# A change to a kernel

A Trainium2 kernel in Tile for eight cores. Each change is traced through the code before it is run; then its result is given, and at the end why.

## The inputs

From the reference program:

~~~python
D_MODEL = 1024
BATCH = 1
SEQ = 512
DEPTH = 2
MEM_LEN = 256
D_MIX = D_MODEL
GLA_WIDTH = 3 * D_MIX // 8
GLA_HEADS = 4
GLA_DV = GLA_WIDTH // GLA_HEADS
GLA_DK = GLA_DV // 2
GLA_RANK = 16
GLA_TAU = 16.0
GLA_CHUNK = 64
DSA_WIDTH = 3 * D_MIX // 8
DSA_DH = 64
DSA_HEADS = DSA_WIDTH // DSA_DH
IDX_HEADS = 8
IDX_DIM = 64
TOPK_MAX = 256
Q_BLOCK = 128
CONV_CH = D_MIX - GLA_WIDTH - DSA_WIDTH
CONV_WIDTH = 31
NUM_BUCKETS = 32
MAX_DISTANCE = 128
X_HEADS = 4
X_DH = 64
N_GROUPS = 4
EXPERTS_PER_GROUP = 4
N_EXPERTS = N_GROUPS * EXPERTS_PER_GROUP
TOPK_EXPERTS = 2
D_EXPERT = 512
NORM_EPS = 1e-6
IN_SIZES = (GLA_HEADS * GLA_DK, GLA_HEADS * GLA_DK, GLA_WIDTH, GLA_RANK, GLA_WIDTH,
            DSA_WIDTH, DSA_WIDTH, DSA_WIDTH, IDX_HEADS * IDX_DIM, IDX_DIM, IDX_HEADS,
            2 * CONV_CH)
D_IN = sum(IN_SIZES)
kernel_name = "hybrid_gla_dsa_conformer_hmoe"
~~~

The reference program's inputs, by name, type and shape, before any split over the cores:

~~~text
x: bfloat16 [1, 512, 1024]
mem: bfloat16 [1, 256, 1024]
rel_bias: bfloat16 [32, 6]
norm_mix: bfloat16 [2, 1024]
w_in: bfloat16 [2, 1024, 3416]
gla_wa2: bfloat16 [2, 16, 192]
gla_ba: bfloat16 [2, 192]
gla_onorm: bfloat16 [2, 96]
dsa_qnorm: bfloat16 [2, 64]
dsa_knorm: bfloat16 [2, 64]
conv_w: bfloat16 [2, 31, 256]
conv_b: bfloat16 [2, 256]
conv_ln_g: bfloat16 [2, 256]
conv_ln_b: bfloat16 [2, 256]
w_out: bfloat16 [2, 1024, 1024]
norm_x: bfloat16 [2, 1024]
norm_mem: bfloat16 [2, 1024]
w_cq: bfloat16 [2, 1024, 256]
w_ckv: bfloat16 [2, 1024, 512]
x_qnorm: bfloat16 [2, 64]
x_knorm: bfloat16 [2, 64]
w_co: bfloat16 [2, 256, 1024]
norm_ffn: bfloat16 [2, 1024]
w_rg: bfloat16 [2, 1024, 4]
b_rg: bfloat16 [2, 4]
w_re: bfloat16 [2, 1024, 16]
b_re: bfloat16 [2, 16]
w_gate: bfloat16 [2, 16, 1024, 512]
w_up: bfloat16 [2, 16, 1024, 512]
w_down: bfloat16 [2, 16, 512, 1024]
~~~

## The kernel

This version passes the check below. Parts that the changes do not touch are left out, as marked.

~~~python
import math
import ml_dtypes
import numpy as np
import concourse.bass as bass
from concourse import mybir
DT = mybir.dt
F = mybir.ActivationFunctionType
A = mybir.AluOpType
AX = mybir.AxisListType
ALL = [list(range(8))]
EPS = 1e-6
NEG = -1.0e30
# ... lines 13 to 51 left out
def kernel(tc, ins, outs):
    nc = tc.nc
    V, S, P, T = nc.vector, nc.scalar, nc.gpsimd, nc.tensor
    f32, bf, f16 = DT.float32, DT.bfloat16, DT.float16
    ET = mybir.EngineType
    out = outs[0]
    cols, cdata = _consts()
    NC = cdata.shape[1]
# ... lines 60 to 65 left out
    cm = np.zeros((8, 128, 256), np.float32)
    for c in range(8):
        t = 64 * c + np.arange(64)
        for hf in range(2):
# ... lines 70 to 76 stand in the diff
        def sb(shape, dtype, tag, bufs=1):
            return pool.tile(shape, dtype, name=tag, tag=tag, bufs=bufs)
        def tmp(shape, dtype=f32):
            n = 1
            for v in shape[1:]:
                n *= v
            n *= 4 if dtype == f32 else 2
            for lim, bufs in ((512, 8), (1024, 7), (2048, 8)):
                if n <= lim:
                    return pool.tile(shape, dtype, name="t%d" % lim, tag="t%d" % lim, bufs=bufs)
            raise ValueError(n)
        def ps(dtype=f32, n=512):
            return psp.tile([128, n], dtype, name="psb", tag="psb", bufs=8)
        def after(d, i):
            if i is not None:
                tc.add_manual_dep(d.ins, i.ins.name, mybir.DependencyInfo(mybir.DependencyClass.Sync, mybir.DependencyReason.DATA), reason="keep bulk loads behind exchanges")
        LNEXP = "natural_log_exp_and_others"
        S.preload_act_table_set(LNEXP)
        pid_sp = nc.sync.partition_id()
        pid_p = nc.gpsimd.partition_id()
        xr = tmp([64, 1024], bf)
        nc.sync.dma_start(out=xr[:], in_=ins["x"][0])
# ... lines 99 to 102 left out
        cwrow = tmp([128, 128], bf)
        V.memset(cwrow[:], 0.0)
        r = 0
        rowof = {}
        for nm in ("norm_mix", "norm_x", "norm_mem", "norm_ffn"):
# ... lines 108 to 113 stand in the diff
            r += 4
        P.dma_start(out=prow[r:r + 2, 0:96], in_=ins["gla_onorm"][:, :])
        rowof["gla_onorm"] = r
        r += 2
        for nm in ("dsa_qnorm", "dsa_knorm", "x_qnorm", "x_knorm"):
            P.dma_start(out=prow[r:r + 2, 0:64], in_=ins[nm][:, :])
            P.dma_start(out=prow[r:r + 2, 64:128], in_=ins[nm][:, :])
            rowof[nm] = r
            r += 2
# ... lines 123 to 129 stand in the diff
            W["wA2"] = sb([128, 8, 584], bf, "wA2")
            nc.sync.dma_start(out=W["wA2"][:], in_=w[:, :, 2320:2904])
            W["wa2"] = sb([16, 192], bf, "wa2")
            nc.sync.dma_start(out=W["wa2"][:], in_=ins["gla_wa2"][l])
        def load_win_b(l):
            w = ins["w_in"][l].rearrange("(k p) n -> p k n", p=128)
# ... lines 136 to 138 left out
        def load_win_c(l, i):
            w = ins["w_in"][l].rearrange("(k p) n -> p k n", p=128)
# ... lines 141 to 145 left out
        def load_rest(l, i):
            W["wo"] = sb([128, 9, 1024], bf, "wo")
            after(nc.sync.dma_start(out=W["wo"][0:96, 0:4, :], in_=ins["w_out"][l, 0:384].rearrange("(g p) n -> p g n", p=96)), i)
            after(nc.sync.dma_start(out=W["wo"][:, 4:9, :], in_=ins["w_out"][l, 384:1024].rearrange("(g p) n -> p g n", p=128)), i)
            wq_ = sb([128, 4096], bf, "wD")
            W["wcq"] = wq_[:, 0:2048].rearrange("p (k n) -> p k n", k=8)
            after(nc.sync.dma_start(out=W["wcq"], in_=ins["w_cq"][l].rearrange("(k p) n -> p k n", p=128)), i)
            W["wco"] = wq_[:, 2048:4096].rearrange("p (k n) -> p k n", k=2)
            after(nc.sync.dma_start(out=W["wco"], in_=ins["w_co"][l].rearrange("(k p) n -> p k n", p=128)), i)
            W["wr"] = sb([128, 8, 20], bf, "wr")
            after(nc.sync.dma_start(out=W["wr"][:, :, 0:4], in_=ins["w_rg"][l].rearrange("(k p) n -> p k n", p=128)), i)
            after(nc.sync.dma_start(out=W["wr"][:, :, 4:20], in_=ins["w_re"][l].rearrange("(k p) n -> p k n", p=128)), i)
            W["br"] = sb([64, 20], bf, "br")
            after(nc.sync.dma_start(out=W["br"][:, 0:4], in_=ins["b_rg"][l].partition_broadcast(64)), i)
            after(nc.sync.dma_start(out=W["br"][:, 4:20], in_=ins["b_re"][l].partition_broadcast(64)), i)
        def load_exp(l, i):
            W["wg"] = sb([128, 2, 8, 512], bf, "wg")
            W["wu"] = sb([128, 2, 8, 512], bf, "wu")
            W["wd"] = sb([128, 2, 4, 1024], bf, "wd")
            for e in range(2):
                after(nc.sync.dma_start(out=W["wg"][:, e], in_=ins["w_gate"][l, e].rearrange("(k p) n -> p k n", p=128)), i)
            for e in range(2):
                after(nc.sync.dma_start(out=W["wu"][:, e], in_=ins["w_up"][l, e].rearrange("(k p) n -> p k n", p=128)), i)
            for e in range(2):
                after(nc.sync.dma_start(out=W["wd"][:, e], in_=ins["w_down"][l, e].rearrange("(k p) n -> p k n", p=128)), i)
        load_win_a(0)
# ... lines 172 to 185 stand in the diff
        S.dma_start(out=ohb[:], in_=ohdram[:, :])
        memr = sb([128, 2, 1024], bf, "wd")
        nc.sync.dma_start(out=memr[:], in_=ins["mem"][0].rearrange("(b p) n -> p b n", p=128))
        eps = sb([128, 1], f32, "eps")
        V.memset(eps[:], EPS)
        ones = sb([128, 128], f32, "ones")
        V.memset(ones[:], 1.0)
# ... lines 193 to 205 left out
        ebf, e0bf, e1bf, jbf = CB("eye"), CB("e0"), CB("e1"), CB("ja")
        e16 = sb([128, 128], f16, "e16")
        S.copy(e16[:], ebf)
        d0 = sb([64, 512], bf, "d0")
        P.memset(d0[:], 1.0)
        P.memset(d0[:].rearrange("p (a b) -> p a b", b=64)[:, :, 0:1], 0.0)
        d8 = sb([64, 16], f32, "d8")
        P.memset(d8[:], 1.0)
        P.memset(d8[:].rearrange("p (a b) -> p a b", b=8)[:, :, 0:1], 0.0)
        iota = sb([64, 128], f16, "iota")
        P.iota(iota[:], pattern=[[1, 128]], base=0, channel_multiplier=0, allow_small_or_imprecise_dtypes=True)
        p_ = ps(bf, 1024)
        for k in range(8):
            T.transpose(p_[:, k * 64:(k + 1) * 64], xr[:, k * 128:(k + 1) * 128], ebf[0:64, 0:64])
# ... lines 220 to 240 stand in the diff
            rs = tmp(shape)
            S.activation(rs[:], ln[:], F.Exp, scale=-0.5)
            return rs
        def rms_stat(x, Tn, tag):
            sq = tmp([128, 8, Tn]) if Tn == 64 else sb([128, 8, Tn], f32, "vall")
            V.tensor_tensor(sq[:, 0:4], x[:, 0:4], x[:, 0:4], A.mult)
            S.activation(sq[:, 4:8], x[:, 4:8], F.Square)
            pt = tmp([128, 2, Tn])
            q_ = ps()
            for i in range(2):
# ... lines 251 to 259 stand in the diff
            for i in range(2):
                ks = slice(i * 4, i * 4 + 4)
                bc = rs[:].unsqueeze(1).to_broadcast([128, 4, 64])
                if n == 1:
                    V.tensor_tensor(hl[:, 0, ks], xg[:, ks], bc, A.mult)
                    continue
                V.tensor_tensor(h[:, ks], xg[:, ks], bc, A.mult)
                S.copy(hl[:, 0, ks], h[:, ks])
            for i in range(2 if n == 2 else 0):
                ks = slice(i * 4, i * 4 + 4)
                V.tensor_tensor(hl[:, 1, ks], h[:, ks], hl[:, 0, ks], A.subtract)
            return hl
        def acc(dst, pairs):
            n = len(pairs)
            for i, (a, b) in enumerate(pairs):
                T.matmul(dst, lhsT=a, rhs=b, start=(i == 0), stop=(i == n - 1))
        def zT(dst, wf, h):
            acc(dst, [(wf(k), h[:, q, k, :]) for q in range(h.shape[1]) for k in range(8)])
        def zW(dst, w, c0, M, h):
            zT(dst, lambda k: w[:, k, c0:c0 + M], h)
        def zR(dst, w, c0, N, h):
            acc(dst, [(h[:, q, k, :], w[:, k, c0:c0 + N]) for q in range(h.shape[1]) for k in range(8)])
        def head_norm(pa, n, tag):
            sq = tmp([128, n])
            S.activation(sq[:], pa, F.Square)
            q_ = ps()
            T.matmul(q_[:, 0:n], lhsT=blk[:], rhs=sq[:], start=True, stop=True)
            rs = rstd_of(q_[:, 0:n], 64, [128, n], tag + "h")
# ... lines 288 to 335 stand in the diff
                for kk in range(2):
                    p_ = ps(bf, 1024)
# ... lines 338 to 344 stand in the diff
                    sq = tmp([128, 128])
                    S.activation(sq[:], mT[:, k, b * 128:(b + 1) * 128], F.Square)
# ... lines 347 to 354 stand in the diff
            mw = sb([128, 2, 4096], bf, "wd")
            wkv = mw[:, 1].rearrange("p (k n) -> p k n", k=8)
            nc.sync.dma_start(out=wkv, in_=ins["w_ckv"][l].rearrange("(k p) n -> p k n", p=128))
            g = G("norm_mem", l, 8)
            if n == 2:
                mh = mw[:, 0].rearrange("p (q k t) -> p q k t", q=2, k=8)
            else:
                mh = mw[:, 0, 0:2048].bitcast(f16).rearrange("p (q k t) -> p q k t", q=1, k=8)
# ... lines 363 to 371 stand in the diff
            kn = head_norm(pk[:, :], 512, "mk")
            km = sb([128, 2, 512], bf, "km%d" % l)
            put([km[:, 0, :], km[:, 1, :]], kn[:], G("x_knorm", l))
            pv = ps()
            for b in range(2):
                acc(pv[:, b * 256:(b + 1) * 256], [(mh[:, q, k, b * 128:(b + 1) * 128], wkv[:, k, 256:512]) for k in range(8) for q in range(n)])
            vm = sb([128, n, 512], hd, "vm%d" % l)
# ... lines 379 to 393 stand in the diff
            with tc.collective(replica_groups=ALL, shared_outs=[ikall[:]], sems=1) as cc:
                (s0,) = cc.sems
                n0 = cc.remote_dma_broadcast_einops(ikall[:], iks[:].rearrange("p a b -> p (a b)"), remote_sem=s0, repeat="R p f -> S p R f")
                cc.wait_inc(s0, n0, acquire=[ikall[:]])
            piq = ps()
            for m in range(4):
                zW(piq[:, m * 64:(m + 1) * 64], wA2, m * 128, 128, hl)
            iq = iqbd[:] if n == 2 else iqbd[:].bitcast(f16)
            for hf in range(2):
                rs_ = slice(hf * 64, hf * 64 + 64)
                put([iq[rs_, q, :, rs_] for q in range(n)], piq[rs_, 0:256].rearrange("p (m t) -> p m t", m=4))
            piw = ps()
            zR(piw[0:64, 0:8], wA2, 576, 8, hl)
# ... lines 407 to 412 stand in the diff
            plr = ps()
            zW(plr[0:16, 0:64], wC, 768, 16, hl)
            lr = tmp([16, 64], f32)
            V.tensor_copy(lr[:], plr[0:16, 0:64])
            wa2 = tmp([16, 192])
            P.tensor_copy(wa2[:], W["wa2"][:])
            pa = ps()
            for g in range(4):
                T.matmul(pa[0:48, g * 64:(g + 1) * 64], lhsT=wa2[:, g * 48:(g + 1) * 48], rhs=lr[:], start=True, stop=True)
            za = tmp([48, 4, 64], f32)
            V.tensor_tensor(za[:], pa[0:48, 0:256].rearrange("p (g t) -> p g t", g=4),
                            G("gla_ba", l, 4, 48).unsqueeze(2).to_broadcast([48, 4, 64]), A.add)
            ab = tmp([48, 4, 64], f32)
            S.activation(ab[:], za[:], F.Abs)
            S.activation(ab[:], ab[:], F.Exp, scale=-1.0)
            S.activation(ab[:], ab[:], F.Ln, bias=1.0)
            V.scalar_tensor_tensor(za[:], za[:], 0.0, ab[:], A.min, A.subtract)
            pgv = ps()
            zR(pgv[0:64, 0:384], wC, 384, 384, hl)
            gsend = sb([64, 8, 288], f32, "gsend")
            P.memset(gsend[32:64, :, 0:192], 0.0)
            for rep in range(2):
# ... lines 435 to 442 stand in the diff
                n0 = cc.remote_dma_broadcast_einops(grecv[:], gsend[:], remote_sem=s0, rearrange="R p S f -> S p R f")
                cc.wait_inc(s0, n0, acquire=[grecv[:]])
            sacc = tmp([128, 512], f32)
            ik_ = ikall[:].rearrange("p r (a t) -> p a r t", a=n)
            for m in range(4):
                p_ = ps()
                pv3 = p_[:, :].rearrange("p (r t) -> p r t", r=8)
                acc(pv3, [(iq[:, a, m, :], ik_[:, b]) for a in range(n) for b in range(n) if a + b < 2])
                rl = tmp([128, 512], f32)
                S.activation(rl[:], p_[:, :], F.Relu)
                if m == 0:
                    V.tensor_scalar(sacc[:], rl[:], iw[:, 0:1], None, A.mult)
                else:
                    V.scalar_tensor_tensor(sacc[:], rl[:], iw[:, m:m + 1], sacc[:], A.mult, A.add)
            p_ = ps()
# ... lines 458 to 465 stand in the diff
                zW(pk[:, m * 64:(m + 1) * 64], wAB, m * 128, 128, hl)
            kn = head_norm(pk[:, 0:192], 192, "k")
            put([ksend[:, q].rearrange("p a b -> p (a b)") for q in range(2)], kn[:], G("dsa_knorm", l))
            vsend = sb([64, n, 384], hd, "vsend")
# ... lines 470 to 475 stand in the diff
            sg = tmp([128, 128], f32)
            sigmoid(sg[:], pc[:, 128:256], [128, 128])
            hb = sb([128, 2, 94], f32, "hb")
# ... lines 479 to 495 stand in the diff
            qn = head_norm(pq[:, 0:192], 192, "q")
# ... lines 497 to 515 stand in the diff
            S.activation(ep[:], bm[:], F.Exp)
            en = tmp([48, 8, 64], f32)
# ... lines 518 to 523 stand in the diff
            qh = tmp([48, 7, 64], f32)
            P.tensor_tensor(qh[:], ep[:, 1:8, :], dd[:].unsqueeze(2).to_broadcast([48, 7, 64]), A.mult)
            p_ = ps()
            for c in range(8):
# ... lines 528 to 533 stand in the diff
            kt = tmp([64, 7, 48], f32)
            S.copy(kt[:].rearrange("p a b -> p (a b)"), p_[0:64, 0:336])
            yy = sb([48, 7, 96], f32, "yy")
            px = [ps(), ps()]
            for c in range(7):
                T.matmul(px[c // 4][0:48, (c % 4) * 96:(c % 4) * 96 + 96], lhsT=kt[:, c, :], rhs=gv[:, c, :], start=True, stop=True)
# ... lines 540 to 545 stand in the diff
                if c > 0:
                    pr_.append((yy[:, c - 1, :], qh[:, c - 1, :]))
                acc(po[0:96, c * 64:(c + 1) * 64], pr_)
            osend = tmp([96, 8, 64], f32)
            S.copy(osend[:].rearrange("p a b -> p (a b)"), po[0:96, :])
            orecv = sb([96, 8, 64], f32, "orecv")
            with tc.collective(replica_groups=ALL, shared_outs=[orecv[:]], sems=1) as cc:
                (s0,) = cc.sems
# ... lines 554 to 611 stand in the diff
            S.copy(t1[:, 0:64], p_[:, 64:128])
            V.tensor_copy(t1[:, 64:128], p_[:, 0:64])
            p_ = ps()
            T.transpose(p_[:, 0:128], t1[:], C("anti"))
            cnd = tmp([128, 129], f32)
            V.tensor_tensor(cnd[:, 0:127], top[:, 0:127], p_[:, 1:128], A.min)
            V.tensor_copy(cnd[:, 127:128], top[:, 127:128])
            V.tensor_copy(cnd[:, 128:129], p_[:, 0:1])
            thr = sb([128, 1], f32, "thr")
            V.tensor_reduce(thr[:], cnd[:], AX.X, A.max)
# ... lines 622 to 630 stand in the diff
                p_ = ps()
                p3 = p_[:, :].rearrange("p (r t) -> p r t", r=8)
                T.matmul(p3, lhsT=qbd[:, 0, m, :], rhs=kv_[:, 0, m], start=True, stop=False)
                T.matmul(p3, lhsT=qbd[:, 1, m, :], rhs=kv_[:, 0, m], start=False, stop=False)
                T.matmul(p3, lhsT=qbd[:, 0, m, :], rhs=kv_[:, 1, m], start=False, stop=False)
                T.matmul(p_[:, :], lhsT=ebf, rhs=bias[:, m, :], start=False, stop=False)
                pls.append(p_)
            for m in range(3):
                p_ = pls[m]
                T.matmul(p_[:, 0:256], lhsT=e0bf, rhs=ngm[:], start=False, stop=False)
                T.matmul(p_[:, 256:512], lhsT=e1bf, rhs=ngm[:], start=False, stop=True)
# ... lines 642 to 645 left out
                S.activation(pe[:], p_[:, :], F.Exp, bias=mx[:], accum_out=sm[:])
# ... lines 647 to 650 left out
                for r_ in range(8):
                    T.transpose(pt_[0:64, r_ * 128:(r_ + 1) * 128], pn[:, r_ * 64:(r_ + 1) * 64], e16[:])
                pT_ = tmp([64, 8, 128], f16)
                S.copy(pT_[:, 0:4].rearrange("p a b -> p (a b)"), pt_[0:64, 0:512])
                V.tensor_copy(pT_[:, 4:8].rearrange("p a b -> p (a b)"), pt_[0:64, 512:1024])
                acc(po[:, m * 128:(m + 1) * 128], [(vall[:, r_, q * 384 + m * 128:q * 384 + (m + 1) * 128], pT_[:, r_, :]) for r_ in range(8) for q in range(n)])
            po3 = po[:, 0:384].rearrange("p (m t) -> p m t", m=3)
# ... lines 658 to 663 stand in the diff
            for m in range(8):
                pairs = []
                for k in (7, 8, 0, 1, 2, 3, 4, 5, 6):
                    np_ = 96 if k < 4 else 128
                    for q in range(n):
                        pairs.append((wo[0:np_, k, m * 128:(m + 1) * 128], mix[0:np_, q, k, :]))
                acc(p_[:, m * 64:(m + 1) * 64], pairs)
            x1 = sb([128, 8, 64], f32, "xT", 2)
            V.tensor_tensor(x1[:].rearrange("p a b -> p (a b)"), p_[:, :], xT[:].rearrange("p a b -> p (a b)"), A.add)
            km, vm = KM[l]
            hl = rms_h(x1, G("norm_x", l, 8), n)
            pq = ps()
            for m in range(2):
                zW(pq[:, m * 64:(m + 1) * 64], W["wcq"], m * 128, 128, hl)
# ... lines 678 to 712 left out
            x2 = sb([128, 8, 64], f32, "xT", 2)
            V.tensor_tensor(x2[:].rearrange("p a b -> p (a b)"), p_[:, :], x1[:].rearrange("p a b -> p (a b)"), A.add)
            hl = rms_h(x2, G("norm_ffn", l, 8), 2)
# ... lines 716 to 746 left out
            with tc.collective(replica_groups=ALL, shared_outs=[hall[0][:], hall[1][:], gg[:]], sems=3) as cc:
                s1 = cc.sems[2]
                for i in range(2):
                    n0 = cc.remote_dma_broadcast_einops(hall[i][:], hrow[:, i * 512:(i + 1) * 512], remote_sem=cc.sems[i], repeat="R p f -> S p R f")
                    cc.wait_inc(cc.sems[i], n0, acquire=[hall[i][:]])
                n1 = cc.remote_dma_broadcast_einops(gg[:], ee[:].rearrange("p (s f) -> p s f", s=8), remote_sem=s1, rearrange="R p S f -> S p R f")
                cc.wait_inc(s1, n1, acquire=[gg[:]])
# ... lines 754 to 772 left out
            wg, wu, wd = W["wg"], W["wu"], W["wd"]
            mo = sb([128, 3, 2048], bf, "vall")
# ... lines 775 to 777 left out
            yT = sb([128, 8, 512], bf, "gsend")
            def moe_pass(i):
# ... lines 780 to 795 left out
                hg = sb([128, 8, 256], bf, "he")
                for kk in range(4):
                    dst = hg[:, kk * 2:kk * 2 + 2, :].rearrange("p a b -> p (a b)")
# ... lines 799 to 805 left out
                he = tmp([128, 2, 4, 128], bf)
                for e in range(2):
# ... lines 808 to 812 left out
                    sl = tmp([128, 512], f32)
# ... lines 814 to 830 left out
                for m in range(8):
                    p_ = ps()
                    acc(p_[:, :], [(ysb[:, e, m * 128:(m + 1) * 128], pgt[:, e, :]) for e in range(2)])
                    if i > 0:
                        V.tensor_tensor(yT[:, m, :], yT[:, m, :], p_[:, :], A.add)
                    elif m % 2 == 0:
                        S.copy(yT[:, m, :], p_[:, :])
# ... lines 838 to 842 left out
                    moe_pass(i)
            yr = sb([128, 2, 8, 4, 64], bf, "kall")
            with tc.collective(replica_groups=ALL, shared_outs=[yr[:]], sems=2) as cc:
# ... lines 846 to 851 stand in the diff
                for r_ in range(8):
                    T.matmul(p_[:, 0:256], lhsT=ebf, rhs=yr[:, i, r_].rearrange("p m t -> p (m t)"), start=(r_ == 0), stop=(r_ == 7))
                xad = V.tensor_tensor(xT[:, i * 4:i * 4 + 4].rearrange("p a b -> p (a b)"), p_[:, 0:256], x2[:, i * 4:i * 4 + 4].rearrange("p a b -> p (a b)"), A.add)
# ... lines 855 to 857 left out
        oall = sb([64, 2, 8, 512], bf, "wu")
        for i in range(2):
            p_ = ps()
            for k in range(4):
                T.transpose(p_[0:64, k * 128:(k + 1) * 128], xT[:, i * 4 + k, :], C("eye"))
            V.tensor_copy(ob[:, i * 512:(i + 1) * 512], p_[0:64, :])
        with tc.collective(replica_groups=ALL, shared_outs=[oall[:]], sems=2) as cc:
            for i in range(2):
                n0 = cc.remote_dma_broadcast_einops(oall[:, i], ob[:, i * 512:(i + 1) * 512], remote_sem=cc.sems[i], repeat="R p f -> S p R f")
                cc.wait_inc(cc.sems[i], n0, acquire=[oall[:, i]])
        for i in range(2):
            nc.sync.dma_start(out=out[0].rearrange("(r p) n -> p r n", p=64)[:, :, i * 512:(i + 1) * 512], in_=oall[:, i])
~~~

## The check

Each version is built for the chip and then run in the instruction-level simulator with its race detector on. The run must end, and the outputs must be finite and agree with the reference within bounds. A version can fail by a data race, a semaphore race, a deadlock, NaN or inf, wrong values, a read of memory that it has not written, or a refusal by the build. The simulator fills memory that was never written with NaN and refuses most reads of bytes that still belong to an earlier tile. Tile gives a tile its slot at its first write; tiles of one tag take their slots in the order in which the code first writes them, while other ready work may be reordered; a deadlock over slots is found when the kernel is built.

## Change 1, to the kernel above

~~~diff
--- before.py
+++ after.py
@@ -70,7 +70,7 @@
             s = hf * 256 + np.arange(256)
             cm[c, hf * 64:(hf + 1) * 64] = np.where(s[None, :] <= t[:, None], -s[None, :] * 1e-30, NEG)
     cmdram = nc.inline_tensor(cm, name="kcausal")
-    toep = nc.dram_tensor("toep", [6, 1024], f32)
+    toep = nc.dram_tensor("toep", [6, 1024], bf)
     pool = tc.tile_pool(name="sb", bufs=1)
     psp = tc.psum_pool(name="ps", bufs=8)
     with pool as pool, psp as psp:
@@ -108,6 +108,7 @@
             S.dma_start(out=prow[r:r + 16, :], in_=ins[nm].rearrange("l (k p) -> (l k) p", p=128))
             rowof[nm] = r
             r += 16
+        P.dma_start(out=cwrow[0:124, :], in_=ins["conv_w"].rearrange("l j (c p) -> (l j c) p", p=128))
         for nm in ("conv_b", "conv_ln_g", "conv_ln_b"):
             P.dma_start(out=prow[r:r + 4, :], in_=ins[nm].rearrange("l (k p) -> (l k) p", p=128))
             rowof[nm] = r
@@ -123,7 +124,6 @@
         P.dma_start(out=prow[r:r + 8, 0:48], in_=ins["gla_ba"].rearrange("l (g p) -> (l g) p", p=48))
         rowof["gla_ba"] = r
         r += 8
-        P.dma_start(out=cwrow[0:124, :], in_=ins["conv_w"].rearrange("l j (c p) -> (l j c) p", p=128))
         W = {}
         def load_win_a(l):
             w = ins["w_in"][l].rearrange("(k p) n -> p k n", p=128)
@@ -172,14 +172,14 @@
         w0 = ins["w_in"][0].rearrange("(k p) n -> p k n", p=128)
         W["wC"] = sb([128, 8, 1168], bf, "wg")
         nc.sync.dma_start(out=W["wC"][:, :, 0:784], in_=w0[:, :, 0:784])
+        cmask = sb([128, 256], f32, "cmask")
+        nc.sync.dma_start(out=cmask[:], in_=cmdram[bass.ds(pid_sp, 1)].rearrange("o p n -> (o p) n"))
         W["wAB"] = sb([128, 8, 1152], bf, "wo")
         nc.sync.dma_start(out=W["wAB"][:, :, 0:768], in_=w0[:, :, 1552:2320])
         W["wD"] = sb([128, 8, 512], bf, "wD")
         nc.sync.dma_start(out=W["wD"][:], in_=w0[:, :, 2904:3416])
         nc.sync.dma_start(out=W["wAB"][:, :, 768:1152], in_=w0[:, :, 1168:1552])
         nc.sync.dma_start(out=W["wC"][:, :, 784:1168], in_=w0[:, :, 784:1168])
-        cmask = sb([128, 256], f32, "cmask")
-        nc.sync.dma_start(out=cmask[:], in_=cmdram[bass.ds(pid_sp, 1)].rearrange("o p n -> (o p) n"))
         rbt = sb([32, 6], bf, "rbt")
         S.dma_start(out=rbt[:], in_=ins["rel_bias"][:, :])
         ohb = tmp([32, 1024], bf)
@@ -220,21 +220,24 @@
         xT = sb([128, 8, 64], f32, "xT", 2)
         V.tensor_copy(xT[:].rearrange("p k t -> p (k t)"), p_[:, 0:512])
         pT = sb([128, 128], f32, "pT")
-        for sl in (slice(0, 64), slice(64, 128)):
+        cwT = sb([128, 124], f32, "cwT")
+        gq8 = sb([128, 2], f32, "gq8")
+        xq8 = sb([128, 2], f32, "xq8")
+        def params(sl):
             p_ = ps(bf, 1024)
             T.transpose(p_[:, 0:64], prow[sl, :], CB("eye")[sl, sl])
             V.tensor_copy(pT[:, sl], p_[:, 0:64])
-        cwT = sb([128, 124], f32, "cwT")
-        p_ = ps(bf, 1024)
-        T.transpose(p_[:, 0:128], cwrow[:], ebf)
-        V.tensor_copy(cwT[:], p_[:, 0:124])
+        params(slice(0, 64))
+        def more_params():
+            params(slice(64, 128))
+            p_ = ps(bf, 1024)
+            T.transpose(p_[:, 0:128], cwrow[:], ebf)
+            V.tensor_copy(cwT[:], p_[:, 0:124])
+            V.tensor_scalar(gq8[:], pT[:, rowof["dsa_qnorm"]:rowof["dsa_qnorm"] + 2], 0.125, None, A.mult)
+            V.tensor_scalar(xq8[:], pT[:, rowof["x_qnorm"]:rowof["x_qnorm"] + 2], 0.125, None, A.mult)
         def G(nm, l, n=1, np_=128):
             a = rowof[nm] + l * n
             return pT[0:np_, a:a + n]
-        gq8 = sb([128, 2], f32, "gq8")
-        V.tensor_scalar(gq8[:], pT[:, rowof["dsa_qnorm"]:rowof["dsa_qnorm"] + 2], 0.125, None, A.mult)
-        xq8 = sb([128, 2], f32, "xq8")
-        V.tensor_scalar(xq8[:], pT[:, rowof["x_qnorm"]:rowof["x_qnorm"] + 2], 0.125, None, A.mult)
         def rstd_of(psum_ap, n, shape, tag):
             ln = tmp(shape)
             S.activation(ln[:], psum_ap, F.Ln, bias=eps[0:shape[0], :], scale=1.0 / n)
@@ -251,9 +254,9 @@
                 V.tensor_reduce(pt[:, i, :], sq[:, i * 4:i * 4 + 4].rearrange("p k t -> p t k"), AX.X, A.add)
                 T.matmul(q_[:, 0:Tn], lhsT=ones[:], rhs=pt[:, i, :], start=(i == 0), stop=(i == 1))
             return rstd_of(q_[:, 0:Tn], 1024, [128, Tn], tag)
-        def rms_h(x, g, n):
+        def rms_h(x, g, n, eng=P):
             xg = tmp([128, 8, 64], f32)
-            P.tensor_tensor(xg[:], x[:], g.unsqueeze(2).to_broadcast([128, 8, 64]), A.mult)
+            eng.tensor_tensor(xg[:], x[:], g.unsqueeze(2).to_broadcast([128, 8, 64]), A.mult)
             rs = rms_stat(x, 64, "n")
             hl = sb([128, n, 8, 64], bf if n == 2 else f16, "hl", 1)
             h = tmp([128, 8, 64], f32) if n == 2 else None
@@ -288,48 +291,61 @@
             kn = tmp([128, n])
             V.tensor_tensor(kn[:], pa, rs[:], A.mult)
             return kn
-        def put(aps, src, g=1.0):
+        def put(aps, src, g=1.0, eng=None):
             S.activation(aps[0], src, F.Copy, scale=g)
             if len(aps) == 2:
-                V.scalar_tensor_tensor(aps[1], src, g, aps[0], A.mult, A.subtract)
+                if eng is None:
+                    V.scalar_tensor_tensor(aps[1], src, g, aps[0], A.mult, A.subtract)
+                else:
+                    eng.tensor_tensor(aps[1], src, aps[0], A.subtract)
         def parts(t, n, f):
             return [f(t, q) for q in range(n)]
-        def sigmoid(dst, src, shape):
+        def sigmoid(dst, src, shape, eng=V):
             a = tmp(shape)
             S.activation(a[:], src, F.Abs)
             S.activation(a[:], a[:], F.Exp, scale=-1.0)
             S.activation(a[:], a[:], F.Ln, bias=1.0)
-            V.scalar_tensor_tensor(a[:], src, 0.0, a[:], A.min, A.subtract)
+            if eng is V:
+                V.scalar_tensor_tensor(a[:], src, 0.0, a[:], A.min, A.subtract)
+            else:
+                b = tmp(shape)
+                eng.tensor_scalar(b[:], src, 0.0, None, A.min)
+                eng.tensor_tensor(a[:], b[:], a[:], A.subtract)
             S.activation(dst, a[:], F.Exp)
         qbd = sb([128, 2, 3, 128], bf, "qbd")
         iqbd = sb([128, 2, 4, 128], bf, "iqbd")
         cbd = sb([128, 2, 2, 128], bf, "cbd")
         V.memset(iqbd[:], 0.0)
-        for t_ in (qbd, cbd):
-            P.memset(t_[:], 0.0)
         halo = sb([128, 9, 60], f32, "halo")
-        P.memset(halo[:, 0], 0.0)
         bias = sb([128, 3, 512], bf, "bias")
         KM = {}
-        def rel_bias_table():
-            ttab = sb([6, 1024], f32, "he")
+        def rel_bias_rows():
+            ttab = sb([6, 1024], bf, "he")
             for i in range(2):
                 p_ = ps()
                 T.matmul(p_[0:6, :], lhsT=rbt[:], rhs=ohb[:, i * 512:(i + 1) * 512], start=True, stop=True)
                 S.copy(ttab[:, i * 512:(i + 1) * 512], p_[0:6, :])
-            S.dma_start(out=toep[:, :], in_=ttab[:])
-            pid_a = nc.scalar.partition_id()
-            tb = sb([128, 3, 512], f32, "vall")
+            nc.sync.dma_start(out=toep[:, :], in_=ttab[:])
+            tb = [sb([128, 2, 512], bf, "yy"), sb([128, 1, 512], bf, "orecv")]
             for h in range(6):
-                base = toep[h:h + 1, bass.ds(448 - pid_a * 64, 575)]
+                base = toep[h:h + 1, bass.ds(448 - pid_sp * 64, 575)]
                 src = bass.AP(base.tensor, base.offset, [[1, 64], [1, 512]])
-                S.dma_start(out=tb[(h % 2) * 64:(h % 2) * 64 + 64, h // 2, :], in_=src)
+                nc.sync.dma_start(out=tb[h // 4][(h % 2) * 64:(h % 2) * 64 + 64, (h // 2) % 2, :], in_=src)
+            return tb
+        def rel_bias_table(tb):
             for m in range(3):
-                tbb = tmp([128, 512], bf)
-                S.copy(tbb[:], tb[:, m, :])
                 p_ = ps()
-                T.matmul(p_[:, :], lhsT=jbf, rhs=tbb[:], start=True, stop=True)
+                T.matmul(p_[:, :], lhsT=jbf, rhs=tb[m // 2][:, m % 2, :], start=True, stop=True)
                 S.copy(bias[:, m, :], p_[:, :])
+        DG = [None]
+        def conv_diag(l, c, eng):
+            if c == 0:
+                DG[0] = sb([128, 2, 31, 128], bf, "wu")
+            cw = cwT[:, l * 62:(l + 1) * 62].rearrange("p (j c) -> p c j", c=2)
+            for j0 in range(0, 31, 4):
+                j1 = min(j0 + 4, 31)
+                eng.tensor_tensor(DG[0][:, c, j0:j1], ebf.unsqueeze(1).to_broadcast([128, j1 - j0, 128]),
+                                  cw[:, c, j0:j1].unsqueeze(2).to_broadcast([128, j1 - j0, 128]), A.mult)
         def mem_norm():
             mT = sb([128, 8, 256], f32, "he")
             for b in range(2):
@@ -338,7 +354,7 @@
                     for k in range(4):
                         T.transpose(p_[:, k * 128:(k + 1) * 128], memr[:, b, (kk * 4 + k) * 128:(kk * 4 + k + 1) * 128], ebf)
                     S.copy(mT[:, kk * 4:kk * 4 + 4, b * 128:(b + 1) * 128], p_[:, 0:512].rearrange("p (k t) -> p k t", k=4))
-            mrs = tmp([128, 2, 128])
+            mrs = sb([128, 2, 128], f32, "km1")
             for b in range(2):
                 q_ = ps()
                 for k in range(8):
@@ -347,8 +363,7 @@
                     T.matmul(q_[:, 0:128], lhsT=ones[:], rhs=sq[:], start=(k == 0), stop=(k == 7))
                 S.activation(mrs[:, b], q_[:, 0:128], F.Ln, bias=eps[:, :], scale=1.0 / 1024)
             S.activation(mrs[:], mrs[:], F.Exp, scale=-0.5)
-            P.tensor_tensor(mT[:], mT[:], mrs[:].rearrange("p b t -> p (b t)").unsqueeze(1).to_broadcast([128, 8, 256]), A.mult)
-            return mT
+            return mT, mrs
         def mem_kv(l, mT):
             n = 2 - l
             hd = bf if n == 2 else f16
@@ -363,9 +378,7 @@
             for k in range(8):
                 S.activation(mh[:, 0, k, :], mT[:, k, :], F.Copy, scale=g[:, k:k + 1])
                 if n == 2:
-                    mg = tmp([128, 256])
-                    P.tensor_scalar(mg[:], mT[:, k, :], g[:, k:k + 1], None, A.mult)
-                    P.tensor_tensor(mh[:, 1, k, :], mg[:], mh[:, 0, k, :], A.subtract)
+                    V.scalar_tensor_tensor(mh[:, 1, k, :], mT[:, k, :], g[:, k:k + 1], mh[:, 0, k, :], A.mult, A.subtract)
             pk = ps()
             for m in range(2):
                 acc(pk[:, m * 256:(m + 1) * 256], [(wkv[:, k, m * 128:(m + 1) * 128], mh[:, q, k, :]) for k in range(8) for q in range(n)])
@@ -379,15 +392,17 @@
             put(parts(vm, n, lambda t, q: t[:, q, :]), pv[:, :])
             return km, vm
         for l in range(2):
+            tc_m = tc.manual_schedule(engines={ET.PE, ET.DVE})
+            tc_m.__enter__()
             n = 2 - l
             hd = bf if n == 2 else f16
-            hl = rms_h(xT, G("norm_mix", l, 8), n)
+            hl = rms_h(xT, G("norm_mix", l, 8), n, V if l == 0 else P)
             wAB, wA2, wC, wD = W["wAB"], W["wA2"], W["wC"], W["wD"]
             iks = sb([128, n, 64], hd, "iks")
             pki = ps()
             wik = tmp([128, 8, 128], bf)
             for i in range(2):
-                P.tensor_copy(wik[:, :, i * 64:(i + 1) * 64], wA2[:, :, 512:576])
+                V.tensor_copy(wik[:, :, i * 64:(i + 1) * 64], wA2[:, :, 512:576])
             zW(pki[:, 0:64], wik, 0, 128, hl)
             put(parts(iks, n, lambda t, q: t[:, q, :]), pki[:, 0:64])
             ikall = sb([128, 8, n * 64], hd, "ikall")
@@ -407,6 +422,13 @@
             iw = sb([128, 4], f32, "iw")
             V.tensor_scalar(iw[0:64, :], piw[0:64, 0:8:2], 8.0 ** -1.5, None, A.mult)
             V.tensor_scalar(iw[64:128, :], piw[0:64, 1:8:2], 8.0 ** -1.5, None, A.mult)
+            if l == 0:
+                for t_ in (qbd, cbd):
+                    P.memset(t_[:], 0.0)
+                P.memset(halo[:, 0], 0.0)
+                more_params()
+                tb = rel_bias_rows()
+                conv_diag(0, 0, V)
             pg = ps()
             for g in range(8):
                 zW(pg[0:48, g * 64:(g + 1) * 64], wC, g * 48, 48, hl)
@@ -435,8 +457,11 @@
                 sl = slice(rep * 4, rep * 4 + 4)
                 S.activation(gsend[0:48, sl, 0:64], pg[0:48, 0:256].rearrange("p (g t) -> p g t", g=4), F.Copy, scale=48.0 ** -0.5)
                 V.tensor_copy(gsend[0:48, sl, 64:128], pg[0:48, 256:512].rearrange("p (g t) -> p g t", g=4))
-                P.tensor_scalar(gsend[0:48, sl, 128:192], za[:], 1.0 / 16.0, None, A.mult)
+                lastg = P.tensor_scalar(gsend[0:48, sl, 128:192], za[:], 1.0 / 16.0, None, A.mult)
                 S.copy(gsend[0:64, sl, 192:288], pgv[0:64, 0:384].rearrange("p (g t) -> p g t", g=4))
+            if l == 0:
+                with tc.issue_after(lastg.ins):
+                    conv_diag(0, 1, P)
             grecv = sb([64, 8, 288], f32, "grecv")
             with tc.collective(replica_groups=ALL, shared_outs=[grecv[:]], sems=1) as cc:
                 (s0,) = cc.sems
@@ -458,8 +483,21 @@
             acc(p_[:, 0:256], [(C("s0"), sacc[:, 0:256]), (C("s1"), sacc[:, 256:512])])
             sc = sb([128, 256], f32, "sc")
             V.tensor_tensor(sc[:], p_[:, 0:256], cmask[:], A.add)
-            if l == 0:
-                rel_bias_table()
+            wk = tmp([128, 256])
+            top = sb([128, 128], f32, "top")
+            def topk_steps():
+                cur = sc
+                for i in range(16):
+                    V.max(out=top[:, i * 8:i * 8 + 8], in_=cur[:])
+                    if i < 15:
+                        V.match_replace(out=wk[:], in_to_replace=top[:, i * 8:i * 8 + 8], in_values=cur[:], imm_value=-3.0e38)
+                        cur = wk
+                    yield
+            tk = topk_steps()
+            def step(k):
+                for _ in range(k):
+                    next(tk, None)
+            step(4)
             ksend = sb([128, 2, 3, 64], bf, "ksend")
             pk = ps()
             for m in range(3):
@@ -470,6 +508,16 @@
             pv = ps()
             zR(pv[0:64, 0:384], wAB, 384, 384, hl)
             put([vsend[:, q, :] for q in range(n)], pv[0:64, 0:384])
+            kall = sb([128, 8, 384], bf, "kall")
+            vall = sb([64, 8, n * 384], hd, "vall")
+            with tc.collective(replica_groups=ALL, shared_outs=[kall[:], vall[:]], sems=2) as cc:
+                s0, s1 = cc.sems
+                n0 = cc.remote_dma_broadcast_einops(kall[:], ksend[:].rearrange("p a b t -> p (a b t)"), remote_sem=s0, repeat="R p f -> S p R f")
+                cc.wait_inc(s0, n0, acquire=[kall[:]])
+                n1 = cc.remote_dma_broadcast_einops(vall[:], vsend[:].rearrange("p a b -> p (a b)"), remote_sem=s1, repeat="R p f -> S p R f")
+                cc.wait_inc(s1, n1, acquire=[vall[:]])
+            kv_ = kall[:].rearrange("p r (a b t) -> p a b r t", a=2, b=3)
+            step(2)
             pc = ps()
             for m in range(4):
                 zW(pc[:, m * 64:(m + 1) * 64], wD, m * 128, 128, hl)
@@ -479,17 +527,10 @@
             V.tensor_tensor(hb[:, :, 30:94], pc[:, 0:128].rearrange("p (c t) -> p c t", c=2), sg[:].rearrange("p (c t) -> p c t", c=2), A.mult)
             hsend = sb([128, 60], f32, "hsend")
             P.tensor_copy(hsend[:].rearrange("p (c t) -> p c t", c=2), hb[:, :, 64:94])
-            kall = sb([128, 8, 384], bf, "kall")
-            vall = sb([64, 8, n * 384], hd, "vall")
-            with tc.collective(replica_groups=ALL, shared_outs=[kall[:], vall[:], halo[:, 1:9, :]], sems=3) as cc:
-                s0, s1, s2 = cc.sems
-                n0 = cc.remote_dma_broadcast_einops(kall[:], ksend[:].rearrange("p a b t -> p (a b t)"), remote_sem=s0, repeat="R p f -> S p R f")
-                cc.wait_inc(s0, n0, acquire=[kall[:]])
-                n1 = cc.remote_dma_broadcast_einops(vall[:], vsend[:].rearrange("p a b -> p (a b)"), remote_sem=s1, repeat="R p f -> S p R f")
-                cc.wait_inc(s1, n1, acquire=[vall[:]])
-                n2 = cc.remote_dma_broadcast_einops(halo[:, 1:9, :], hsend[:], remote_sem=s2, repeat="R p f -> S p R f")
-                cc.wait_inc(s2, n2, acquire=[halo[:, 1:9, :]])
-            kv_ = kall[:].rearrange("p r (a b t) -> p a b r t", a=2, b=3)
+            with tc.collective(replica_groups=ALL, shared_outs=[halo[:, 1:9, :]], sems=1) as cc:
+                (s0,) = cc.sems
+                n0 = cc.remote_dma_broadcast_einops(halo[:, 1:9, :], hsend[:], remote_sem=s0, repeat="R p f -> S p R f")
+                cc.wait_inc(s0, n0, acquire=[halo[:, 1:9, :]])
             pq = ps()
             for m in range(3):
                 zW(pq[:, m * 64:(m + 1) * 64], wAB, 768 + m * 128, 128, hl)
@@ -497,19 +538,23 @@
             for hf in range(2):
                 rs_ = slice(hf * 64, hf * 64 + 64)
                 put([qbd[rs_, q, :, rs_] for q in range(2)], qn[rs_, :].rearrange("p (m t) -> p m t", m=3), gq8[rs_, l:l + 1])
+            step(2)
             pr = ps()
             for g in range(4):
                 zW(pr[0:96, g * 64:(g + 1) * 64], wC, 784 + g * 96, 96, hl)
             rsg = sb([96, 256], f32, "rsg")
             sigmoid(rsg[:], pr[0:96, 0:256], [96, 256])
             V.scalar_tensor_tensor(rsg[:], rsg[:], G("gla_onorm", l, 1, 96), pr[0:96, 0:256], A.mult, A.mult)
+            step(1)
             if l == 0:
-                mT = mem_norm()
+                rel_bias_table(tb)
+                mTr = mem_norm()
             gq, gk, gl, gv = grecv[0:48, :, 0:64], grecv[0:48, :, 64:128], grecv[0:48, :, 128:192], grecv[:, :, 192:288]
             lac = tmp([48, 8, 64], f32)
             S.copy(lac[:], gl)
             bb = tmp([48, 8, 64], f32)
             V.tensor_tensor_scan(bb[:].rearrange("p a b -> p (a b)"), d0[0:48, :], lac[:].rearrange("p a b -> p (a b)"), 0.0, A.mult, A.add)
+            step(1)
             bm = tmp([48, 8, 64], f32)
             P.tensor_tensor(bm[:], bb[:], bb[:, :, 32:33].to_broadcast([48, 8, 64]), A.subtract)
             ep = tmp([48, 8, 64], f32)
@@ -518,6 +563,7 @@
             S.activation(en[:], bm[:], F.Exp, scale=-1.0)
             P.tensor_tensor(ep[:], ep[:], gq, A.mult)
             V.tensor_tensor(en[:], en[:], gk, A.mult)
+            step(1)
             dd = sb([48, 7], f32, "dd")
             P.tensor_tensor(dd[:], bm[:, 0:7, 63], bb[:, 1:8, 32], A.add)
             S.activation(dd[:], dd[:], F.Exp)
@@ -528,6 +574,7 @@
                 T.matmul(p_[0:64, c * 64:(c + 1) * 64], lhsT=en[:, c, :], rhs=ep[:, c, :], start=True, stop=True)
             at = tmp([64, 8, 64], f32)
             V.tensor_tensor(at[:], p_[0:64, :].rearrange("p (c t) -> p c t", c=8), C("tri")[0:64, :].unsqueeze(1).to_broadcast([64, 8, 64]), A.mult)
+            step(1)
             p_ = ps()
             for c in range(7):
                 T.transpose(p_[0:64, c * 48:(c + 1) * 48], en[:, c, :], C("eye")[0:48, 0:48])
@@ -540,6 +587,8 @@
             V.tensor_copy(yy[:, 0, :], px[0][0:48, 0:96])
             for c in range(1, 7):
                 V.scalar_tensor_tensor(yy[:, c, :], yy[:, c - 1, :], dd[:, c - 1:c], px[c // 4][0:48, (c % 4) * 96:(c % 4) * 96 + 96], A.mult, A.add)
+                if c % 2 == 0:
+                    step(1)
             po = ps()
             for c in range(8):
                 pr_ = [(gv[:, c, :], at[:, c, :])]
@@ -554,58 +603,7 @@
                 n0 = cc.remote_dma_broadcast_einops(orecv[:], osend[:], remote_sem=s0, rearrange="R p S f -> S p R f")
                 cc.wait_inc(s0, n0, acquire=[orecv[:]])
             mix = sb([128, n, 9, 64], hd, "mix")
-            hcp = P.tensor_copy(hb[:, :, 0:30], halo[:, bass.ds(pid_p, 1), :].rearrange("p o (c t) -> p (o c) t", c=2))
-            dg = sb([128, 2, 31, 128], bf, "wu")
-            cw = cwT[:, l * 62:(l + 1) * 62].rearrange("p (j c) -> p c j", c=2)
-            with tc.issue_after(hcp.ins):
-                for c in range(2):
-                    for j0 in range(0, 31, 4):
-                        j1 = min(j0 + 4, 31)
-                        P.tensor_tensor(dg[:, c, j0:j1], ebf.unsqueeze(1).to_broadcast([128, j1 - j0, 128]),
-                                        cw[:, c, j0:j1].unsqueeze(2).to_broadcast([128, j1 - j0, 128]), A.mult)
-            hbl = sb([128, n, 2, 94], hd, "hbl")
-            put([hbl[:, q] for q in range(n)], hb[:])
-            pcv = ps()
-            for c in range(2):
-                acc(pcv[:, c * 64:(c + 1) * 64], [(dg[:, c, j, :], hbl[:, q, c, j:j + 64]) for j in range(31) for q in range(n)])
-            cv = tmp([128, 2, 64], f32)
-            for c in range(2):
-                S.activation(cv[:, c, :], pcv[:, c * 64:(c + 1) * 64], F.Identity, bias=G("conv_b", l, 2)[:, c:c + 1])
-            p_ = ps()
-            acc(p_[:, 0:64], [(ones[:], cv[:, 0, :]), (ones[:], cv[:, 1, :])])
-            mu = tmp([128, 64], f32)
-            S.activation(mu[:], p_[:, 0:64], F.Copy, scale=1.0 / 256.0)
-            P.tensor_tensor(cv[:], cv[:], mu[:].unsqueeze(1).to_broadcast([128, 2, 64]), A.subtract)
-            csq = tmp([128, 2, 64], f32)
-            S.activation(csq[:], cv[:], F.Square)
-            p_ = ps()
-            acc(p_[:, 0:64], [(ones[:], csq[:, 0, :]), (ones[:], csq[:, 1, :])])
-            rs = rstd_of(p_[:, 0:64], 256, [128, 64], "c")
-            P.tensor_tensor(cv[:], cv[:], rs[:].unsqueeze(1).to_broadcast([128, 2, 64]), A.mult)
-            for c in range(2):
-                S.activation(cv[:, c, :], cv[:, c, :], F.Identity, scale=G("conv_ln_g", l, 2)[:, c:c + 1], bias=G("conv_ln_b", l, 2)[:, c:c + 1])
-            sigmoid(csq[:], cv[:], [128, 2, 64])
-            P.tensor_tensor(cv[:], cv[:], csq[:], A.mult)
-            put([mix[:, q, 7:9, :] for q in range(n)], cv[:])
-            o4 = orecv[:, 0:4, :].rearrange("p a b -> p (a b)")
-            sq = tmp([96, 256], f32)
-            osq = S.activation(sq[:], o4, F.Square)
-            load_rest(l, osq)
-            p_ = ps()
-            T.matmul(p_[0:96, 0:256], lhsT=ones[0:96, 0:96], rhs=sq[:], start=True, stop=True)
-            rs = rstd_of(p_[0:96, 0:256], 96, [96, 256], "o")
-            P.tensor_tensor(rs[:], rs[:], rsg[:], A.mult)
-            og = tmp([96, 256], f32)
-            P.tensor_tensor(og[:], rs[:], o4, A.mult)
-            put([mix[0:96, q, 0:4, :].rearrange("p a b -> p (a b)") for q in range(n)], og[:])
-            wk = tmp([128, 256])
-            top = sb([128, 128], f32, "top")
-            cur = sc
-            for i in range(16):
-                V.max(out=top[:, i * 8:i * 8 + 8], in_=cur[:])
-                if i < 15:
-                    V.match_replace(out=wk[:], in_to_replace=top[:, i * 8:i * 8 + 8], in_values=cur[:], imm_value=-3.0e38)
-                    cur = wk
+            step(16)
             p_ = ps()
             T.transpose(p_[:, 0:128], top[:], C("eye"))
             t1 = tmp([128, 128], f32)
@@ -622,9 +620,44 @@
             V.tensor_scalar(thr[:], thr[:], -1.0e29, None, A.max)
             ngm = tmp([128, 256], bf)
             V.tensor_scalar(ngm[:], sc[:], thr[:], MSK, A.is_lt, A.mult)
-            if l == 0:
-                for ll in range(2):
-                    KM[ll] = mem_kv(ll, mT)
+            tc_m.__exit__(None, None, None)
+            hcp = P.tensor_copy(hb[:, :, 0:30], halo[:, bass.ds(pid_p, 1), :].rearrange("p o (c t) -> p (o c) t", c=2))
+            dg = DG[0]
+            hbl = sb([128, n, 2, 94], hd, "hbl")
+            put([hbl[:, q] for q in range(n)], hb[:], eng=P)
+            pcv = ps()
+            for c in range(2):
+                acc(pcv[:, c * 64:(c + 1) * 64], [(dg[:, c, j, :], hbl[:, q, c, j:j + 64]) for j in range(31) for q in range(n)])
+            cv = tmp([128, 2, 64], f32)
+            for c in range(2):
+                S.activation(cv[:, c, :], pcv[:, c * 64:(c + 1) * 64], F.Identity, bias=G("conv_b", l, 2)[:, c:c + 1])
+            p_ = ps()
+            acc(p_[:, 0:64], [(ones[:], cv[:, 0, :]), (ones[:], cv[:, 1, :])])
+            mu = tmp([128, 64], f32)
+            S.activation(mu[:], p_[:, 0:64], F.Copy, scale=1.0 / 256.0)
+            P.tensor_tensor(cv[:], cv[:], mu[:].unsqueeze(1).to_broadcast([128, 2, 64]), A.subtract)
+            csq = tmp([128, 2, 64], f32)
+            S.activation(csq[:], cv[:], F.Square)
+            p_ = ps()
+            acc(p_[:, 0:64], [(ones[:], csq[:, 0, :]), (ones[:], csq[:, 1, :])])
+            rs = rstd_of(p_[:, 0:64], 256, [128, 64], "c")
+            P.tensor_tensor(cv[:], cv[:], rs[:].unsqueeze(1).to_broadcast([128, 2, 64]), A.mult)
+            for c in range(2):
+                S.activation(cv[:, c, :], cv[:, c, :], F.Identity, scale=G("conv_ln_g", l, 2)[:, c:c + 1], bias=G("conv_ln_b", l, 2)[:, c:c + 1])
+            sigmoid(csq[:], cv[:], [128, 2, 64], eng=P)
+            P.tensor_tensor(cv[:], cv[:], csq[:], A.mult)
+            put([mix[:, q, 7:9, :] for q in range(n)], cv[:], eng=P)
+            o4 = orecv[:, 0:4, :].rearrange("p a b -> p (a b)")
+            sq = tmp([96, 256], f32)
+            osq = S.activation(sq[:], o4, F.Square)
+            load_rest(l, osq)
+            p_ = ps()
+            T.matmul(p_[0:96, 0:256], lhsT=ones[0:96, 0:96], rhs=sq[:], start=True, stop=True)
+            rs = rstd_of(p_[0:96, 0:256], 96, [96, 256], "o")
+            P.tensor_tensor(rs[:], rs[:], rsg[:], A.mult)
+            og = tmp([96, 256], f32)
+            P.tensor_tensor(og[:], rs[:], o4, A.mult)
+            put([mix[0:96, q, 0:4, :].rearrange("p a b -> p (a b)") for q in range(n)], og[:], eng=P)
             po = ps()
             pls = []
             for m in range(3):
@@ -658,6 +691,12 @@
             for hf in range(2):
                 rs_ = slice(hf * 64, hf * 64 + 64)
                 put([mix[rs_, q, 4:7, :] for q in range(n)], po3[rs_, :, rs_])
+            if l == 0:
+                mT, mrs = mTr
+                for k in range(8):
+                    V.tensor_tensor(mT[:, k], mT[:, k], mrs[:].rearrange("p b t -> p (b t)"), A.mult)
+                for ll in range(2):
+                    KM[ll] = mem_kv(ll, mT)
             load_exp(l, osq)
             wo = W["wo"]
             p_ = ps()
@@ -846,6 +885,9 @@
                 for i in range(2):
                     n0 = cc.remote_dma_broadcast_einops(yr[:, i], yT[:, i * 4:i * 4 + 4].rearrange("p m (s t) -> p m s t", s=8), remote_sem=cc.sems[i], rearrange="R p m S t -> S p R m t")
                     cc.wait_inc(cc.sems[i], n0, acquire=[yr[:, i]])
+            if l == 0:
+                conv_diag(1, 0, V)
+                conv_diag(1, 1, P)
             xT = sb([128, 8, 64], f32, "xT", 2)
             for i in range(2):
                 p_ = ps()
~~~

### Trace

1. The diff, in order.
   - `toep` becomes bf16.
   - The `cwrow` load moves up the Pool queue and the `cmask` load moves up the sync queue.
   - `pT` is filled in two calls, with `cwT`, `gq8` and `xq8` deferred to `more_params`.
   - `rms_h`, `put` and `sigmoid` gain an `eng` argument.
   - The memsets of `qbd`, `cbd` and `halo[:, 0]` move into layer 0.
   - The bias table splits in two, using tags "he", "yy" and "orecv".
   - `conv_diag` fills tag "wu" early.
   - `mrs` moves to tag "km1", its multiply moves to DVE, and `mem_kv` moves after attention.
   - A manual schedule covers PE and DVE.
   - Top-k becomes a generator.
   - The three-tensor collective splits in two.
   - The conv and GLA-norm block moves below `ngm`.

2. Parameters. Does anything read `pT` columns 64 to 127, `cwT`, `gq8` or `xq8` before `more_params()`? The four norms take 16 rows each, so rows 0 to 63 hold `norm_mix`, `norm_x`, `norm_mem` and `norm_ffn`, which `params(slice(0, 64))` covers. Before `more_params()` layer 0 reads only `G("norm_mix", l, 8)`, since the `put` of `iks` and of `iq` use g=1.0. `gla_ba`, `dsa_knorm`, `gq8` and `conv_b` are read afterwards. `cwrow` is memset on DVE before its DMA in code order. No early read.

3. Lifetimes of the staging rows. `cwrow` (256 bytes, tag t512) now lives into layer 0, and `prow`, whose allocation is left out, does too. `rms_stat` adds `pt` (512 bytes), `ln` and `rs` (256 bytes each). Even with `prow` in t512 that is five of eight slots. In t2048, `ohb` stays live beside `xg`, `sq`, `h` and `wik`: five of eight.

4. Bias table values. `ttab` holds one-hot selections of bf16 `rbt`, so the bf16 copy is exact, assuming `ohb` is one-hot as its name says, and the old code rounded to bf16 in `tbb` anyway. Head h=0 lands in `tb[0]` low partitions, index 0; h=3 in `tb[0]` high, index 1; h=5 in `tb[1]` high, index (5//2)%2=0. The reader uses `tb[m // 2][:, m % 2, :]`: m=0, 1, 2 give (0,0), (0,1), (1,0). They match. For offsets, the start is at most 448, plus 63+511, giving 1022, inside 1024.

5. Ordering through `toep`. The write and six reads now go from the sync queue, and the Trainium skill's DMA page says one queue does not order a read behind a write; only the completion semaphore does. Who waits? Tile tracks read-after-write on the tensor; the AP still names `base.tensor`, which is `toep`. The dynamic start uses `pid_sp`, taken from `nc.sync`, the engine that issues. It closes through the tracked dependency.

6. Shared tags. "yy": `tb[0]` is 2048 bytes against `yy` at 7*96*4=2688. "orecv": 1024 against 2048. `rel_bias_table(tb)` makes the last reads of both before `yy` and `orecv` are first written in code order. Can a peer write `orecv` while `tb[1]` is still read? The collective lists `orecv` in `shared_outs`, and its ready signals hold peers until the slot is released. "km1": `mrs` is 1024 bytes against 2048, last read in the eight DVE multiplies before `mem_kv(1, ...)` writes `km`. "he": `ttab` is finished by its DMA before `mT`; `mT` ends in `mem_kv`, before `hg`. Lines 642 to 650 are partly left out and show no use of "he".

7. Tag "wu". Layer 0: both halves of `DG[0]` are written, read by `pcv`, then `load_exp` takes the slot in code order. Layer 1: `conv_diag(1, 0, V)` follows the `moe_pass` calls, which are the readers of `wu`; `oall` follows layer 1's experts. Size is 15872 against 16384 bytes. The bodies of `load_win_b` and `load_win_c` are left out; the printed layer-0 projections use "wg", "wo", "wD" and "wA2". Each layer's `dg = DG[0]` names the right tile.

8. Top-k. Steps are 4, 2, 2, then one each after `rsg`, `bb`, `en` and `at`, then c=2, 4, 6: 4+2+2+4+3=15. `step(16)` runs the sixteenth, and `next(tk, None)` absorbs exhaustion. Trip 0 reads `sc` and writes `wk`; trip 7 reads and rewrites `wk`; trip 15 only fills `top[:, 120:128]`. The transpose of `top` follows.

9. Could `wk`, held long in t1024 (7 slots), or manual order cause a slot deadlock? Slots come from a free pool, so `wk` occupies one. `head_norm` at 192 columns takes `sq`, `ln`, `rs` and `kn`, at most four live; the sigmoid takes one. In the GLA part t2048 holds `lac`, `bb`, `bm`, `ep`, `en`, `qh`, `at`, `kt` and `osend` at various times; `bm` and `bb` end with `dd` before `qh`, so fewer than eight. DVE and PE follow code order, and each instruction depends only on earlier code, so the earliest unissued one can always advance. `ngm` (512 bytes) in the conv block sits with `cv`, `csq`, `a` and `b`: five of eight in t512.

10. Pool operands. The PSUM page of the Trainium skill forbids GpSimd any PSUM operand. The `eng=P` calls take `hb`, `cv` and `og`, all SBUF; the PSUM-sourced ones (`pc`, `pr`, `po3` and `pv` among them) keep the DVE default. In `sigmoid`, `b` = min(x,0) minus ln(1+exp(-|x|)) gives the same value. `put` without g is used only where g is 1.0.

11. Split collectives and memsets. `kall` and `vall` have sems 0 and 1 with their own acquires; `halo[:, 1:9]` has its own one. `hcp` reads `halo` after acquire, and `halo[:, 0]` is memset on Pool before it. `qbd` is zeroed before its `put`; `cbd` before cross attention. `hbl` reads `hb` after `hcp`.

12. `mem_kv`. The DVE multiplies finish `mT` before both calls, and `V.scalar_tensor_tensor` computes mT*g minus `mh[:, 0]`, equal to the removed Pool pair. All SBUF inputs of the DVE ops start at partition 0, so the different-quadrant hang does not arise. `load_exp` still follows, so "wd" passes memr, mw, `wd` in order.

13. Weighing: no step left a fault. The riskiest new access is the peers' write into the "orecv" slot that held `tb[1]`; `rel_bias_table(tb)` before it, together with `shared_outs=[orecv[:]]`, closes it. Residual doubt lies in the omitted loaders and in the manual schedule. The forecast is a pass.

Verdict before the run: it passes the check (chance of passing: 80 in 100).

### Result

The version passed the check.

## Why change 1 passed

A near version deadlocked:

~~~text
concourse.bass_interp.DeadlockException: Deadlock detected!
Tile wu_3266 (needed by I-3275, InstTensorTensor from kernel.py::347) is waiting for a slot of tag 'wu' (without tag= or offset=, a tile's tag is its name) of pool 'sb' (bufs=1); all of that tag's slots are held by wu_1454.
Tile wd_1470 (needed by I-1472, InstActivation from kernel.py::379) is waiting for a slot of tag 'wd' (without tag= or offset=, a tile's tag is its name) of pool 'sb' (bufs=1); all of that tag's slots are held by wd_1455.
[cut]
~~~

From that version to this one:

~~~diff
--- before.py
+++ after.py
@@ -692,5 +692,4 @@
                 rs_ = slice(hf * 64, hf * 64 + 64)
                 put([mix[rs_, q, 4:7, :] for q in range(n)], po3[rs_, :, rs_])
-            load_exp(l, osq)
             if l == 0:
                 mT, mrs = mTr
@@ -699,4 +698,5 @@
                 for ll in range(2):
                     KM[ll] = mem_kv(ll, mT)
+            load_exp(l, osq)
             wo = W["wo"]
             p_ = ps()
~~~

The place that could most easily break is tag "wd", one slot (`bufs=1`). In layer 0 `memr`, the `mw` of each `mem_kv` call, and the `W["wd"]` of `load_exp` pass through it. Tile gives slots of one tag in the order of first writes. A tile gives its slot up only after its last reader.

The near version has `load_exp(l, osq)` ahead of `KM[ll] = mem_kv(ll, mT)`. The expert weights then take the slot, and `mw` must wait for their readers, the `moe_pass` work. That work hangs on `x2`, `x1` and the cross attention, which opens with `km, vm = KM[l]`, made by `mem_kv`. The circle is closed.

The message shows it: wd_1470, needed by I-1472, an InstActivation at line 379 (the write of `mh` in `mem_kv`, by the hunk headers), waits while wd_1455 (`W["wd"]`, numbered directly after wu_1454 as `load_exp` makes them) holds the slot. wu_3266, needed by an InstTensorTensor at line 347 (in `conv_diag`, called for layer 1 on DVE or Pool), waits for wu_1454. That is a follow-on, since the experts never read `wu`.

In the passing version `load_exp(l, osq)` stands after `mem_kv`, so both `mw` tiles have their readers earlier in the code. The deciding rule is the checker's slot rule, confirmed by the message. For the near version no program was built, so nothing of it reaches a chip.

The trace in hindsight. The forecast was right. Step 12 decided it: "`load_exp` still follows, so "wd" passes memr, mw, wd in order" is the line the near run tests, though the step does not draw the circle through `KM[l]`, and step 13 ranks the "orecv" slot as riskier. No step's conclusion proved false here. Step 7 rested partly on left-out loaders, step 6 on a ready signal that is not printed, and step 9 on a general argument about code order that must be made per tag. Its premise that "each instruction depends only on earlier code" does not cover waits for a slot: in the near version the write of `mw` waits for readers of `W["wd"]` that stand later in the code. The pass settles, for the simulator, the doubt about the manual schedule and the loaders.

To carry over. When a one-slot tag is shared by a staging tile and a bulk load, and code is moved past the load, check that nothing the load's readers need still has to take that slot after it.
